# A change to a kernel

A Trainium2 kernel in raw Bass. Each change is traced through the code before it is run; then its result is given, and at the end why.

## The inputs

From the reference program:

~~~python
D_MODEL = 1024
BATCH = 1
SEQ = 256
DEPTH = 2
DEC_BATCH = 8
DEC_SEQ = 1
PAST_LEN = 1024
PAGE_SIZE = 128
N_A_LAYERS = DEPTH // 2
N_B_LAYERS = DEPTH - N_A_LAYERS
D_PLE = 256
D_FF = 2816
EPS = 1e-6
SSM_EXPAND = 2
D_INNER = SSM_EXPAND * D_MODEL
SSM_HEAD_DIM = 64
SSM_HEADS = D_INNER // SSM_HEAD_DIM
SSM_GROUPS = 8
HEADS_PER_GROUP = SSM_HEADS // SSM_GROUPS
D_STATE = 128
CONV_W = 4
CONV_DIM = D_INNER + 2 * SSM_GROUPS * D_STATE
SSD_CHUNK = 128
ATT_HEAD_DIM = 64
ATT_HEADS = D_MODEL // ATT_HEAD_DIM
ATT_KV_HEADS = 4
ATT_GROUP = ATT_HEADS // ATT_KV_HEADS
WINDOW = 128
Q_BLOCK = 128
ROPE_THETA = 10000.0
kernel_name = "yoco_mamba2_swa_sink_macaron_decoder_step"
F32 = jnp.float32
~~~

The reference program's inputs, by name, type and shape:

~~~text
x_prompt: float32 [1, 256, 1024]
x_sample: float32 [8, 1, 1024]
state_ssm: float32 [1, 8, 32, 64, 128]
state_conv: float32 [1, 8, 3, 4096]
cache_k: float32 [8, 128, 4, 64]
cache_v: float32 [8, 128, 4, 64]
p_prompt: float32 [2, 1, 256, 256]
p_sample: float32 [2, 8, 1, 256]
ffn1_norm: float32 [2, 1024]
ffn1_wi: float32 [2, 1024, 5632]
ffn1_wo: float32 [2, 2816, 1024]
mix_norm: float32 [2, 1024]
ffn2_norm: float32 [2, 1024]
ffn2_wi: float32 [2, 1024, 5632]
ffn2_wo: float32 [2, 2816, 1024]
ple_norm: float32 [2, 1024]
ple_gate: float32 [2, 1024, 1024]
ple_proj: float32 [2, 256, 1024]
ssm_in: float32 [1, 1024, 6176]
ssm_conv_w: float32 [1, 4, 4096]
ssm_conv_b: float32 [1, 4096]
ssm_dt_bias: float32 [1, 32]
ssm_a_log: float32 [1, 32]
ssm_d: float32 [1, 32]
ssm_norm: float32 [1, 2048]
ssm_out: float32 [1, 2048, 1024]
kv_norm: float32 [1024]
w_kv: float32 [1024, 512]
k_norm: float32 [64]
w_q: float32 [1, 1024, 1024]
q_norm: float32 [1, 64]
attn_sinks: float32 [1, 16]
w_o: float32 [1, 1024, 1024]
~~~

## The kernel

This version passes the check below. Parts that the changes do not touch are left out, as marked.

~~~python
from contextlib import ExitStack
import numpy as np
import concourse.bass as bass
from concourse import mybir
F32 = mybir.dt.float32
F32R = mybir.dt.float32r
ACT = mybir.ActivationFunctionType
ALU = mybir.AluOpType
AX = mybir.AxisListType
P = 128
D = 1024
KT = D // P
T = 256
SEQS = 8
N = T + SEQS
FT = 2816 // P
EPS = 1e-6
HEADS = 32
XT = 16
G = 8
CT = 32
WINDOW = 128
AH = 16
RING = 4
# ... lines 25 to 32 left out
A0, _a = {}, 0
for _name, _n in STAGES:
    A0[_name] = _a
# ... lines 36 to 42 left out
HREADY = {"f1o0": 0, "sout": FT, "f2o0": FT + XT, "f1o1": 2 * FT + XT, "o": 3 * FT + XT, "f2o1": 3 * FT + XT + 8}
HEAD_TILES, HEAD_BATCH = 10, 5
C_ID, C_TRI, C_ONE, C_BLK, C_ROT, C_COS, C_SIN, C_MASK = 0, 128, 256, 384, 512, 640, 640 + N, 640 + 2 * N
C_IND, C_SEL = C_MASK + 384, C_MASK + 388
C_EPS = C_SEL + G
C_WIN = C_EPS + 1
NC_ = C_WIN + 38
G_F1, G_MIX, G_F2, G_PLE, G_KV = 0, 16, 32, 48, 64
# ... lines 51 to 64 stand in the diff
                 y_out, ssm_p, conv_p, kv_p, ssm_s, conv_s, k_old, v_old, kv_new):
    dtx_rows = nc.dram_tensor("dtx_rows", (SEQS, XT * P), F32, kind="Internal").ap()
    with ExitStack() as ctx:
        def sb(name, shape, dt=F32):
            return ctx.enter_context(nc.sbuf_tensor(name, shape, dt))
        def sem(name):
            return ctx.enter_context(nc.semaphore(name))
# ... lines 72 to 78 left out
        with nc.sbuf_tensor("h0", [P, 4, XT * P], F32) as h0buf_:
            h0buf = [h0buf_[:, b, :] for b in range(4)]
        hh = sb("hh", [P, FT, N], F32R)
        hl = sb("hl", [P, FT, N], F32R)
        xact = sb("xact", [P, CT, N])
        with nc.sbuf_tensor("xh2", [P, KT, N], F32R) as xh2, nc.sbuf_tensor("xl2", [P, KT, N], F32R) as xl2:
            pass
        zs = sb("zs", [P, XT, N])
# ... lines 87 to 91 left out
        vs = sb("vs", [P, NV])
        avec = sb("avec", [P, 1])
        gsq = sb("gsq", [P, 2, N])
        small = sb("small", [P, 1024])
        bank = [ctx.enter_context(nc.psum_tensor(f"bank{b}", [P, 512], F32)) for b in range(8)]
        ident, tri, ones = cs[:, C_ID:C_ID + P], cs[:, C_TRI:C_TRI + P], cs[:, C_ONE:C_ONE + P]
        eps = cs[:, C_EPS:C_EPS + 1]
# ... lines 99 to 105 left out
        a_free = sem("a_free")
# ... lines 107 to 116 left out
        hh_ready = sem("hh_ready")
        hl_ready = sem("hl_ready")
# ... lines 119 to 125 left out
        dve_step = sem("dve_step")
# ... lines 127 to 134 left out
        dt_d_step = sem("dt_d_step")
        dt_a_step = sem("dt_a_step")
        dec_sum = sem("dec_sum")
        dec_act = sem("dec_act")
        pre_p = sem("pre_p")
        pre_d = sem("pre_d")
        pre_a = sem("pre_a")
# ... lines 142 to 144 left out
        h0_landed = [sem(f"h0_landed{b}") for b in range(4)]
        h0_used = sem("h0_used")
        y_dec = sem("y_dec")
# ... lines 148 to 159 left out
        z_silu = sem("z_silu")
        gated = sem("gated")
        gated_sq = sem("gated_sq")
        gated_sum = sem("gated_sum")
        gated_var = sem("gated_var")
        gated_std = sem("gated_std")
        gn_ready = sem("gn_ready")
        st_out = [sem("st_out0"), sem("st_out1")]
        conv_out = sem("conv_out")
# ... lines 169 to 190 left out
        s_max = sem("s_max")
        s_exp = sem("s_exp")
        s_prob = sem("s_prob")
        p_tr = sem("p_tr")
# ... lines 195 to 200 stand in the diff
        o_ = N
        dtT = [small[:, o_ + 32 * c:o_ + 32 * c + 32] for c in range(2)]
        o_ += 64
        da4 = [small[:, o_ + P * c:o_ + P * c + P] for c in range(2)]
        tok = sb("tok", [P, 2, 3, HEADS])
        da_bc = sb("da_bc", [P, SEQS, HEADS])
        da_d = sb("da_d", [P, XT, SEQS])
        dt_d = sb("dt_d", [P, XT, SEQS])
        dtx_d = sb("dtx_d", [P, XT, SEQS])
        bc_d = sb("bc_d", [P, G, SEQS])
        b_d = sb("b_d", [P, G, SEQS])
        c_d = sb("c_d", [P, G, SEQS])
        t1d = sb("t1d", [P, XT, SEQS])
        state = sb("state", [P, 2, 256])
        decraw = sb("decraw", [P, CT, SEQS])
        tail = sb("tail", [P, CT, 3])
        zf = zs[:, :, :].rearrange("p k n -> p (k n)")
        convs = zf[:, 8 * N:8 * N + 768].rearrange("p (k w s) -> p k w s", k=CT, w=3)
        dgl = zf[0:64, 12 * N:12 * N + 256].rearrange("p (s h) -> p s h", s=SEQS)
        cwork = zf[:, 13 * N:13 * N + 256].rearrange("p (k s) -> p k s", k=CT)
        csum = xact[:, :, T:N]
# ... lines 222 to 226 left out
        cum4 = hl[:, 17, 0:2 * P]
# ... lines 228 to 253 left out
        def link(eng, step, count, ins):
            count[0] += 1
            ins.then_inc(step, 1)
            eng.wait_ge(step, count[0])
# ... lines 258 to 278 left out
        def _(pe):
# ... lines 280 to 285 left out
            def unit_a(stage, i, j, b_wait=None, x_wait=False, rh=xh, rl=xl, kv_wait=False, banks=4):
                u, _, s = unit(U0[stage], i, j)
                out = bank[(A0[stage] + j) % banks]
                pe.wait_ge(lo_ready, u + 1)
                pe.wait_ge(a_free, A0[stage] + j + 4 * i + 5 - banks)
                if b_wait is not None:
                    pe.wait_ge(b_free, 8 * b_wait + (A0[stage] + j) % 4 + 1)
                for k in range(KT):
                    if x_wait:
                        pe.wait_ge(xl_ready, XREADY[stage] + k + 1)
                    if kv_wait:
                        pe.wait_ge(kvl_ready, k + 1)
                    mm = split_products(out[:, 0:N], s, k, rh[:, k, :], rl[:, k, :], k == 0, k == KT - 1)
                mm.then_inc(unit_used, 1)
# ... lines 300 to 343 left out
            def decode_scores(q, kp):
# ... lines 345 to 349 left out
                for b in range(2):
                    hs = slice(64 * b, 64 * b + 64)
                    c_ = 8 * q + 4 * kp
                    mm = pe.matmul(bank[b][:, c_:c_ + 4], kc[hs, kp, q, :], qf[hs, 4 * kp:4 * kp + 4, T + q], start=True, stop=True)
                if q == SEQS - 1 and kp == 1:
                    mm.then_inc(dec_p, 1)
            def decode_values(q):
                if q == 0:
                    pe.wait_ge(dec_d, 4)
                for kp in range(2):
                    for b in range(2):
                        c_ = 8 * q + 4 * kp
                        mm = pe.matmul(bank[0][64 * b:64 * b + 64, c_:c_ + 4], vc[:, q, 64 * (2 * kp + b):64 * (2 * kp + b) + 64],
# ... lines 363 to 386 left out
            def unit_b(stage, u, s, kt, where, order, first, hready):
# ... lines 388 to 391 left out
                for m in order:
# ... lines 393 to 396 left out
                    mm = split_products(bank[m][:, 0:N], s, m, rh, rl, first, False)
                mm.then_inc(unit_used, 1)
            def stage_b(stage, n, after):
# ... lines 400 to 411 left out
                pe.wait_ge(hl_ready, h0_ + n)
                for m in range(KT):
                    for j in (n - 2, n - 1):
                        mm = split_products(bank[m][:, 0:N], (U0[stage] + j) % RING, m, hh[:, j, :], hl[:, j, :], False, j == n - 1)
                    if m < KT - 1:
                        mm.then_inc(b_done, 1)
                mm.then_inc(unit_used, 2)
            def embed(stage, layer):
                pe.wait_ge(pl_ready, layer + 1)
                for j in range(2):
                    u, _, s = unit(U0[stage], 0, j)
                    pe.wait_ge(lo_ready, u + 1)
                    for m in range(4):
                        a = A0[stage] + 4 * j + m
                        pe.wait_ge(a_free, a + 1)
                        for k in range(2):
                            mm = split_products(bank[a % 4][:, 0:N], s, 2 * m + k, ph[:, k, :], pl[:, k, :], k == 0, k == 1)
                        mm.then_inc(unit_used if m == 3 else pj_done, 1)
            def chunk_in(k):
# ... lines 431 to 436 left out
                pe.transpose(bank[4][:, 256:384], xact[:, 2 * g, r], ident)
                pe.transpose(bank[4][:, 384:512], xact[:, 2 * g + 1, r], ident).then_inc(ssd_in, 1)
                pe.wait_ge(ssd_sel, k + 1)
                if k > 0:
                    pe.wait_ge(ssd_exp, k)
                pe.matmul(bank[5][:, 0:512], diffLg[k % 2], diffR[c], start=True, stop=False)
                pe.matmul(bank[5][:, 0:512], ident_r, mask_r.unsqueeze(1).to_broadcast([P, 4, P]), start=False, stop=True).then_inc(ssd_diff, 1)
            def chunk_out(k):
# ... lines 445 to 451 stand in the diff
                for h in range(4):
                    pe.matmul(yb[64 * (h % 2):64 * (h % 2) + 64, 256 * (h // 2) + 128 * c:256 * (h // 2) + 128 * c + 128],
                              xdt[k % 2][:, 64 * h:64 * h + 64], Dm[k % 2][:, 128 * h:128 * h + 128],
                              start=h < 2, stop=c == 0, skip_group_check=True)
                if k > 0:
                    pe.wait_ge(ssd_carry, k)
                mm = pe.matmul(bank[3][:, 0:256], cbb[k % 2][:, 128:256], xte[k % 2], start=True, stop=True)
                if c == 1:
                    mm = pe.matmul(bank[3][:, 256:512], xact[:, 24 + g, 128:256], h1, start=True, stop=True)
                mm.then_inc(ssd_part, 1)
            def add_inter(g):
                pe.wait_ge(ssd_isc, g + 1)
                for n_ in range(2):
                    mm = pe.matmul(bank[6 + g % 2][:, 256 * n_ + 128:256 * n_ + 256], isc[:, 128 * n_:128 * n_ + 128], ident,
                                   start=False, stop=True, skip_group_check=True)
                mm.then_inc(ssd_tr, 1)
            def decode_state(q):
                pe.wait_ge(h0_landed[q % 4], 16 * (q // 4 + 1))
                for j in range(XT):
                    mm = pe.matmul(bank[2][:, 8 * j + q:8 * j + q + 1], h0buf[q % 4][:, 128 * j:128 * j + 128],
# ... lines 472 to 510 stand in the diff
                if 0 <= k < 2 * G:
                    chunk_in(k)
                if 0 <= k - 3 < 2 * G and k % 2 == 1:
                    add_inter((k - 3) // 2)
                if 0 <= k - 1 < 2 * G:
# ... lines 516 to 527 stand in the diff
            embed("pp0", 0)
            stage_b("f2o0", FT, "pg0")
            first_units_p("pg0", 2)
            ffn_in("f1i1", None, rh=xh2, rl=xl2)
            for j in range(4):
                unit_a("kv", 0, j, kv_wait=(j == 0))
            stage_b("f1o1", FT, "q")
            for t in range(HEAD_TILES + 6):
                if t < KT:
                    unit_a("q", 0, t, 3 if t < 4 else None, x_wait=(t == 0))
                if t == 0:
                    pe.wait_ge(b_free, 8 * 4)
                    for c in range(2):
                        for n_ in range(2):
                            mm = pe.transpose(bank[7][:, 256 * c + 128 * n_:256 * c + 128 * n_ + 128], vf[:, n_, 128 * c:128 * c + 128], ident)
                    mm.then_inc(v_tr, 1)
# ... lines 544 to 554 left out
            def scores(e):
                t, b = e // 2, e % 2
                hs = slice(64 * b, 64 * b + 64)
# ... lines 558 to 563 left out
                pe.matmul(bank[4 + b][:, 128:384], qf[hs, t, 128:256], k[:, 0:256], start=True, stop=True).then_inc(s_done, 1)
            def transposes(e):
# ... lines 566 to 568 left out
                for n_ in range(3):
                    mm = pe.transpose(bank[6 + e % 2][:, 128 * n_:128 * n_ + 128], sm[e % 3][:, 128 * n_:128 * n_ + 128], ident)
                mm.then_inc(p_tr, 1)
            def weighted_sum(e):
                t, b = e // 2, e % 2
                pe.wait_ge(p_read, e + 1)
                if t >= 2 and b == 0:
                    pe.wait_ge(hl_ready, HREADY["o"] + t - 1)
                ob = bank[2 + t % 2][64 * b:64 * b + 64, :]
                v_ = slice(64 * (2 * (t // 4) + b), 64 * (2 * (t // 4) + b) + 64)
                pe.matmul(ob[:, 0:128], vtok[:, 0, v_], pT_[e % 2][:, 0:128], start=True, stop=True)
                pe.matmul(ob[:, 128:256], vtok[:, 0, v_], pT_[e % 2][:, 128:256], start=True, stop=False)
                pe.matmul(ob[:, 128:256], vtok[:, 1, v_], pT_[e % 2][:, 256:384], start=False, stop=True).then_inc(pv_done, 1)
# ... lines 582 to 584 left out
            for e in range(AH + 3):
                if 0 <= e - 2 < AH:
                    transposes(e - 2)
                if 0 <= e - 3:
                    weighted_sum(e - 3)
# ... lines 590 to 596 stand in the diff
            stage_b("f2o1", FT, "pg1")
            first_units_p("pg1", 5)
        @block.scalar
        def _(act):
            steps = [0]
            def round_unit(u, q, s):
                act.wait_ge(raw_landed[s], q * 16 + 16)
                act.wait_ge(unit_used, u + 1)
                act.activation(whi[:, s, :], raw[:, s, :], ACT.Copy).then_inc(hi_ready, 1)
            def ahead(stage, i, j):
                if U0[stage] + RING + j < NU:
                    round_unit(*unit(U0[stage] + RING, i, j))
# ... lines 609 to 616 left out
            def high_x(m, gain, xh=xh):
                act.activation(xh[:, m, :], x[:, m, :], ACT.Copy, scale=vs[:, gain + m:gain + m + 1]).then_inc(xh_ready, 1)
            def square_x(m):
                act.activation(sq3[:, m, :], x[:, m, :], ACT.Square).then_inc(sq_ready, 1)
# ... lines 621 to 663 left out
            def gates(gate, layer, gain):
                root(gate)
                for j in range(KT + 2):
                    if j < KT:
                        ahead(gate, 0, j)
                        act.wait_ge(a_free, A0[gate] + j + 1 + 4)
# ... lines 670 to 673 left out
            def split_p(layer):
                act.wait_ge(p_landed, 16 * (layer + 1))
                act.activation(ph[:, :, :], gsq[:, :, :], ACT.Copy).then_inc(ph_ready, 1)
            def head_square(n_, tile, a):
                act.wait_ge(a_free, a + 1 + 4)
                if n_ < 2:
                    act.wait_ge(hl_ready, HREADY["o"])
                else:
                    act.wait_ge(head_sum, n_ - 1)
                act.activation(aw[:, n_ % 2, :], tile, ACT.Square).then_inc(head_sq, 1)
            def head_root(batch):
# ... lines 685 to 687 left out
                act.activation(aw[0:20, 3, :], bank[5][0:20, 0:N], ACT.Sqrt, scale=1.0 / 64, bias=eps[0:20]).then_inc(head_std, 1)
# ... lines 689 to 697 left out
            ahead_all("f1o0", FT)
            split_x(G_MIX, 0, "f1o0", FT)
            ahead("sin", 0, 0)
            root("sin")
# ... lines 702 to 707 stand in the diff
                one = (lambda a: a[:, p, :]) if isinstance(i, int) else (lambda a: a[:, bass.ds(tile, 1), :].rearrange("p a n -> p (a n)"))
                act.activation(one(xact)[:, 0:T], xraw[:, p, 3:259], ACT.Identity, scale=cw3(i, p, tile), bias=cb(i, p, tile)).then_inc(conv_first, 1)
            def cw3(i, p, tile):
                c = V_CW + 3 * CT
                return vs[:, c + p:c + p + 1] if isinstance(i, int) else vs[:, bass.ds(tile + c, 1)]
            def cb(i, p, tile):
                return vs[:, V_CB + p:V_CB + p + 1] if isinstance(i, int) else vs[:, bass.ds(tile + V_CB, 1)]
            def conv_silu(i, p, tile):
                t_ = xact[:, p, 0:T] if isinstance(i, int) else xact[:, bass.ds(tile, 1), 0:T].rearrange("p a n -> p (a n)")
                act.activation(t_, t_, ACT.Silu).then_inc(conv_act, 1)
            def conv_body(i, j0):
                for p in range(4):
                    ahead("sin", *((0, j0 + p) if isinstance(i, int) else (i - 1, j0 + p)))
                    first = isinstance(i, int) and p == 0
                    if not first:
                        act.wait_ge(conv_sum, 3 * (i * 4) + 3 * p)
                    tap_last(i, p, i * 4 + p)
                    if not first:
                        conv_silu(i, p - 1, i * 4 + (p - 1))
            conv_body(0, 1)
            with act.Fori(1, CT // 4) as i:
# ... lines 729 to 758 stand in the diff
                if 0 <= k < 2 * G:
                    if k + 1 < 2 * G:
                        select(k + 1)
                    act.wait_ge(ssd_diff, k + 1)
                    if k >= 2:
                        act.wait_ge(ssd_part, k - 1)
                    act.activation(Dm[k % 2], bank[5][:, 0:512], ACT.Exp).then_inc(ssd_exp, 1)
                if s_ in NORM_AT:
                    g = NORM_AT.index(s_)
# ... lines 768 to 786 stand in the diff
            act.wait_ge(gated_sum, 8)
            act.dma_start(gsq[:, :, :], pT[0]).then_inc(p_landed, 16)
            ffn_in("f2i0", "f2o0", 1, lambda: split_p(0))
# ... lines 790 to 794 left out
            def kv_high():
                for m in range(KT):
                    act.activation(xh[:, m, :], x[:, m, :], ACT.Copy, scale=vs[:, G_KV + m:G_KV + m + 1]).then_inc(kvh_ready, 1)
# ... lines 798 to 811 left out
            def decode_exp():
                act.wait_ge(dec_a_go, 1)
                act.activation(dP, dS, ACT.Exp, bias=dm[:, 1:2], accum_out=dm[:, 2:3])
                act.activation(dm[:, 3:4], dm[:, 1:2], ACT.Exp, bias=vs[:, V_SINKD:V_SINKD + 1]).then_inc(dec_a, 1)
# ... lines 816 to 847 left out
        def _(dve):
            steps = [0]
# ... lines 850 to 852 left out
            def ahead(stage, i, j):
                if U0[stage] + RING + j < NU:
                    low_unit(*unit(U0[stage] + RING, i, j))
# ... lines 856 to 884 left out
            def take(dst, stage, j, i=0, cols=slice(0, N), signal=True, banks=4):
                dve.wait_ge(unit_used, U0[stage] + j + 4 * i + 1 + RING)
                ins = dve.tensor_tensor(dst, bank[(A0[stage] + j) % banks][:, cols], rstd[:, cols], ALU.mult)
                return ins.then_inc(a_free, 1) if signal else ins
# ... lines 889 to 988 left out
            t_, e_, m_, r_, s_, s2_, a_ = (zs[0:64, k, :] for k in range(7))
# ... lines 990 to 992 left out
            dve.wait_ge(unit_used, U0["sin"] + 1 + RING)
            dve.tensor_tensor(t_, bank[A0["sin"] % 4][0:64, 0:N], rstd[0:64, :], ALU.mult).then_inc(a_free, 1)
            dve.wait_ge(a_free, A0["sin"] + 1 + 4)
# ... lines 996 to 1001 left out
            dt_step(dve.tensor_tensor(s_, e_, r_, ALU.mult))
            dt_step(dve.tensor_tensor(s2_, s_, s_, ALU.mult))
            dt_step(dve.tensor_scalar(a_, s2_, 1.0 / 17, None, ALU.mult))
            for k in (15, 13, 11, 9, 7, 5, 3):
                dt_step(dve.scalar_tensor_tensor(out=a_, in0=a_, scalar=1.0 / k, in1=s2_, op0=ALU.add, op1=ALU.mult))
            dt_step(dve.scalar_tensor_tensor(out=a_, in0=a_, scalar=1.0, in1=s_, op0=ALU.add, op1=ALU.mult))
            dt_step(dve.scalar_tensor_tensor(out=a_, in0=a_, scalar=2.0, in1=m_, op0=ALU.mult, op1=ALU.add))
# ... lines 1009 to 1014 stand in the diff
                    i_ = i - 1
                    dst = decraw[:, bass.ds(tile, 1), :].rearrange("p a n -> p (a n)")
                else:
                    i_ = 0
                    dst = decraw[:, tile, :]
                take(xraw[:, p, 3:259], "sin", j, i_, slice(0, T), signal=False).then_inc(conv_raw, 1)
                take(dst, "sin", j, i_, slice(T, N))
            def conv_taps(i, p):
                tile = p if i is None else i * 4 + p
                fixed = i is None or isinstance(i, int)
                xr = xraw[:, p % 4, :]
                out = xact[:, tile, 0:T] if fixed else xact[:, bass.ds(tile, 1), 0:T].rearrange("p a n -> p (a n)")
                tl = tail[:, tile, :] if fixed else tail[:, bass.ds(tile, 1), :].rearrange("p a n -> p (a n)")
                dve.wait_ge(conv_first, tile + 1)
                dve.tensor_copy(tl, xr[:, T:T + 3])
                for k in range(3):
                    w = vs[:, V_CW + CT * k + tile:V_CW + CT * k + tile + 1] if fixed else vs[:, bass.ds(tile + (V_CW + CT * k), 1)]
                    if k > 0:
                        dve.wait_ge(conv_sum, tile * 3 + k)
                    dve.scalar_tensor_tensor(out=out, in0=xr[:, k:k + T], scalar=w, in1=out, op0=ALU.mult, op1=ALU.add).then_inc(conv_sum, 1)
            def conv_body(i, j0):
                for p in range(4):
                    conv_in(i, p, j0 + p)
                    if p > 0 or not isinstance(i, int):
# ... lines 1039 to 1087 stand in the diff
                ind = lambda n0, n1: cs[n0:n1, C_IND:C_IND + 4].unsqueeze(2).to_broadcast([n1 - n0, 4, P])
                cum_ = cum4[:, P * c:P * c + P].bitcast(F32)
                dve.tensor_tensor(R[0:64], cum_[0:64].unsqueeze(1).to_broadcast([64, 4, P]), ind(0, 64), ALU.mult)
                dve.tensor_copy(R[64:128], ind(64, 128))
# ... lines 1092 to 1110 stand in the diff
                link(dve, dve_step, steps, dve.tensor_tensor(t1d[:, :, :], bank[2][:, 0:128].rearrange("p (k s) -> p k s", k=XT), da_d[:, :, :], ALU.mult))
                link(dve, dve_step, steps, dve.tensor_tensor(dt_d[:, :, :].rearrange("p (g t) s -> p g t s", g=G), bc_d[:, :, :].unsqueeze(2).to_broadcast([P, G, 2, SEQS]),
                                                             dtx_d[:, :, :].rearrange("p (g t) s -> p g t s", g=G), ALU.mult))
                link(dve, dve_step, steps, dve.tensor_tensor(t1d[:, :, :], t1d[:, :, :], dt_d[:, :, :], ALU.add))
                xd = xact[:, 0:XT, T:N]
                link(dve, dve_step, steps, dve.tensor_tensor(xd, xd, vs[:, V_D:V_D + XT].unsqueeze(2).to_broadcast([P, XT, SEQS]), ALU.mult))
                dve.tensor_tensor(xd, xd, t1d[:, :, :], ALU.add).then_inc(y_dec, 1)
# ... lines 1118 to 1121 left out
            def chunk_in(k):
# ... lines 1123 to 1130 left out
                dve.tensor_tensor(by_head(xte[k % 2]), by_head(bank[4][:, 256:512]), heads(tok[:, c, 1, 4 * g:4 * g + 4]), ALU.mult).then_inc(ssd_read, 1)
            def carry(k):
# ... lines 1133 to 1139 left out
                dve.tensor_tensor(by_head(isc), by_head(bank[3][:, 256:512]), heads(tok[:, 1, 0, 4 * g:4 * g + 4]), ALU.mult).then_inc(ssd_isc, 1)
# ... lines 1141 to 1143 left out
                dve.tensor_tensor(state[:, g % 2, :], h1, bank[3][:, 0:256], ALU.add).then_inc(ssd_carry, 1)
            def decay(k):
                dve.wait_ge(ssd_exp, k + 1)
                dve.wait_ge(ssd_read, k + 1)
                dve.tensor_tensor(by_head(Dm[k % 2]), by_head(Dm[k % 2]), cbb[k % 2][:, 0:128].unsqueeze(1).to_broadcast([P, 4, P]), ALU.mult).then_inc(ssd_mm, 1)
            def finish(g):
                dve.wait_ge(ssd_tr, g + 1)
                for n_ in range(2):
                    xt_ = xact[:, 2 * g + n_, 0:T]
                    ins = dve.scalar_tensor_tensor(out=xt_, in0=xt_, scalar=vs[:, V_D + 2 * g + n_:V_D + 2 * g + n_ + 1],
                                                   in1=bank[6 + g % 2][:, 256 * n_:256 * n_ + 256], op0=ALU.mult, op1=ALU.add)
# ... lines 1155 to 1170 stand in the diff
                if 0 <= k - 3 < 2 * G and k % 2 == 1:
                    finish((k - 3) // 2)
                if 0 <= k < 2 * G:
# ... lines 1174 to 1189 stand in the diff
                    ins.then_inc(dtx_row, 1)
            ahead_all("sout", XT)
            add_b("sout", XT, 1.0, G_F2, "f2i0")
            ffn_in("f2i0", "f2o0", 1, lambda: low_p(0))
# ... lines 1194 to 1222 left out
            def decode_step(n_):
# ... lines 1224 to 1239 left out
                else:
                    for b in range(2):
                        hs = slice(64 * b, 64 * b + 64)
# ... lines 1243 to 1245 left out
                        ins = dve.tensor_tensor(o32[hs].rearrange("p (k i) s -> p s k i", k=2), od3,
# ... lines 1247 to 1271 left out
            for e in range(AH + 4):
# ... lines 1273 to 1289 left out
                if e >= 5 and e % 2 == 1:
                    t = (e - 5) // 2
                    dve.wait_ge(hh_ready, HREADY["o"] + t + 1)
                    dve.tensor_tensor(hl[:, t, 0:T], bank[2 + t % 2][:, 0:T], hh[:, t, 0:T].bitcast(F32), ALU.subtract).then_inc(hl_ready, 1)
# ... lines 1294 to 1301 left out
        def _(pool):
            steps = [0]
            def add_squares(stage):
# ... lines 1305 to 1308 left out
                pool.tensor_tensor(two(0), two(0), two(2), ALU.add).then_inc(sq_pair, 1)
                pool.wait_ge(sq_ready, first + 8)
                pool.tensor_tensor(two(4), two(4), two(6), ALU.add).then_inc(sq_pair, 1)
                pool.wait_ge(sq_pair, n + 2)
                pool.tensor_tensor(two(0), two(0), two(4), ALU.add).then_inc(sq_pair, 1)
                pool.wait_ge(sq_pair, n + 3)
                pool.tensor_tensor(sq3[:, 0, :], sq3[:, 0, :], sq3[:, 1, :], ALU.add).then_inc(sq_pair, 1)
# ... lines 1316 to 1318 left out
            add_squares("sin")
            pool.wait_ge(sums_done, 2)
            for q in range(4):
                pool.dma_start(h0buf[q], ssm0[q]).then_inc(h0_landed[q], 16)
            pool.wait_ge(dec_sum, 1)
            pool.wait_ge(conv_sum, 3 * CT)
# ... lines 1325 to 1336 stand in the diff
            pool.wait_ge(pre_a, 3)
            pool.wait_ge(ssd_y, G)
            for q in range(SEQS):
                if q > 0:
                    pool.wait_ge(late_out, 16 * q)
                pool.dma_start(lateA, ssm0[q]).then_inc(late_in[0], 16)
                pool.dma_start(lateB, dtx_rows[q:q + 1, :].to_broadcast([P, XT * P])).then_inc(late_in[1], 16)
# ... lines 1344 to 1352 left out
            pool.wait_ge(gn_ready, XT)
# ... lines 1354 to 1362 left out
            pool.dma_start(kv_new[0], kf[:, :, T:N]).then_inc(kv_out, 16)
            pool.dma_start(kv_new[1], vf[:, :, T:N]).then_inc(kv_out, 16)
# ... lines 1365 to 1435 left out
    ssm0 = a["state_ssm"][0].transpose(0, 3, 1, 2).reshape(SEQS, P, XT * P)
# ... lines 1437 to 1444 left out
    ins = {k: nc.dram_tensor(k, v_.shape, mybir.dt.from_np(v_.dtype), kind="ExternalInput").ap() for k, v_ in arrays.items()}
# ... lines 1446 to 1463 left out
~~~

## The check

Each version is built for the chip and then run in the instruction-level simulator with its race detector on. The run must end, and the outputs must be finite and agree with the reference within bounds. A version can fail by a data race, a semaphore race, a deadlock, NaN or inf, wrong values, a read of memory that it has not written, or a refusal by the build. The simulator fills memory that was never written with NaN and refuses most reads of bytes that still belong to an earlier tile. The race detector takes semaphore waits and drains, with what follows from them, as order. Queue order serves between TensorE's matmuls and transposes, except in the row-tile case below; on another engine it does not order a compute instruction's write after an earlier compute instruction's read, whatever the distance. It also counts as data races, when nothing orders them, two engines on one PSUM bank and 32-partition quadrant, reads included; two matmuls from different row tiles of one tiling mode into one bank and quadrant; and two Pool instructions in which different Q7 cores both read or both write the same 16 partitions, the cores being counted from each operand's start partition. A wait on an engine's compute instruction covers its earlier compute instructions. Most reads of SBUF or PSUM bytes last written under another tensor's name are refused, padding included.

## Change 1, to the kernel above

~~~diff
--- before.py
+++ after.py
@@ -51,14 +51,15 @@
 V_CW, V_CB, V_D, V_NG, V_ALOG, V_DTB, V_KN, V_QN, V_SINKD, V_SINK = 72, 200, 232, 248, 264, 265, 266, 267, 268, 269
 NV = 269 + AH
 DT_STEPS = 18
-CHUNK0 = 3
-H0_AT = 2
-NORM_AT = [11, 12, 13, 14, 16, 17, 19, 21]
+CHUNK0 = 1
+H0_AT = 7
+NORM_AT = [12, 13, 14, 15, 16, 17, 18, 19]
 ROOT_AFTER = {1: (0, 2), 3: (2, 4), 5: (4, 6), 6: (6, 7), 7: (7, 8)}
-APPLY_AT = [13, 14, 15, 16, 18, 19, 20, 21]
-Z_AT = list(range(12)) + [15, 16, 17, 18]
-SILU_AT = {9: (0, 8), 16: (8, 12), 19: (12, 16)}
-SLOTS = NORM_AT[-1] + 1
+APPLY_AT = [15, 16, 17, 18, 18, 19, 20, 20]
+Z_AT = list(range(12)) + [13, 14, 15, 16]
+SILU_AT = {9: (0, 8), 15: (8, 12), 17: (12, 16)}
+DEC_AT = 17
+SLOTS = 21
 def unit(base, i, j):
     return base + j + 4 * i, (base + j) // RING + i, (base + j) % RING
 def trunk_kernel(nc, weights, xT, pT, cst, vec, convst, ssm0, kcT, vc_in, ck, cv,
@@ -195,6 +196,9 @@
         p_read = sem("p_read")
         dec_o = sem("dec_o")
         dec_l = sem("dec_l")
+        dn_d = sem("dn_d")
+        dn_a = sem("dn_a")
+        dn_p = sem("dn_p")
         pv_done = sem("pv_done")
         block = ctx.enter_context(nc.Block())
         dd = small[0:64, 0:N]
@@ -445,7 +449,7 @@
                 g, c = k // 2, k % 2
                 yb = bank[6 + g % 2]
                 pe.wait_ge(ssd_mm, k + 1)
-                if k == 0:
+                if k == 2:
                     pe.wait_ge(pre_d, 6)
                 if g >= 2 and c == 0:
                     pe.wait_ge(ssd_y, g - 1)
@@ -472,39 +476,41 @@
                                    c_d[:, j // 2, q:q + 1], start=True, stop=True)
                 mm.then_inc(h0_used, 1)
             def norm_sums(g):
+                if g == 0:
+                    pe.wait_ge(pre_d, 6)
                 pe.wait_ge(gated_sq, g + 1)
                 if g > 0:
                     pe.wait_ge(gated_var, g)
-                pe.matmul(bank[2][:, 0:N], ones, gsq[:, 0, :], start=True, stop=False)
-                pe.matmul(bank[2][:, 0:N], ones, gsq[:, 1, :], start=False, stop=True).then_inc(gated_sum, 1)
+                pe.matmul(bank[1][:, 0:T], ones, gsq[:, 0, 0:T], start=True, stop=False)
+                pe.matmul(bank[1][:, 0:T], ones, gsq[:, 1, 0:T], start=False, stop=True).then_inc(gated_sum, 1)
             ffn_in("f1i0", None)
             stage_b("f1o0", FT, "sin")
             first_units("sin", 5, 0)
+            pe.wait_ge(dt_d_step, DT_STEPS)
+            pe.transpose(bank[4][:, 0:64], dd[:, 0:128], ident[0:64, 0:64])
+            pe.transpose(bank[4][:, 64:128], dd[:, 128:256], ident[0:64, 0:64]).then_inc(pre_p, 1)
+            pe.wait_ge(pre_d, 1)
+            for c in range(2):
+                dta = da4[c][:, 0:HEADS]
+                pe.matmul(bank[5][:, 64 * c:64 * c + 32], tri, dta, start=True, stop=True)
+                pe.matmul(bank[5][:, 64 * c + 32:64 * c + 64], ones, dta, start=True, stop=True)
+                mm = pe.matmul(bank[6][:, 128 * c:128 * c + 128], da4[c], tri, start=True, stop=True)
+            mm.then_inc(pre_p, 1)
             with pe.Fori(0, 7) as i:
                 for j in range(5, 9):
                     unit_a("sin", i, j)
             def z_unit(s_):
                 if s_ in Z_AT:
-                    unit_a("sin", 0, 33 + Z_AT.index(s_), banks=2)
-            pe.transpose(bank[4][:, 0:64], dd[:, 0:128], ident[0:64, 0:64])
-            pe.transpose(bank[4][:, 64:128], dd[:, 128:256], ident[0:64, 0:64]).then_inc(pre_p, 1)
-            z_unit(0)
-            pe.wait_ge(pre_d, 1)
-            for c in range(2):
-                dta = da4[c][:, 0:HEADS]
-                pe.matmul(bank[5][:, 64 * c:64 * c + 32], tri, dta, start=True, stop=True)
-                pe.matmul(bank[5][:, 64 * c + 32:64 * c + 64], ones, dta, start=True, stop=True)
-                mm = pe.matmul(bank[2][:, 128 * c:128 * c + 128], da4[c], tri, start=True, stop=True)
-            mm.then_inc(pre_p, 1)
-            z_unit(1)
-            pe.wait_ge(pre_d, 3)
-            pe.wait_ge(a_free, A0["sin"] + 33 + 4)
-            pe.matmul(bank[7][:, 0:256], ones[32:64, :], dgl[32:64], start=True, stop=True)
-            pe.matmul(bank[6][:, 0:256], ones[0:32, :], dgl[0:32], start=True, stop=True)
-            pe.matmul(bank[3][:, 0:64], ones, bc_d[:, :, :], start=True, stop=True).then_inc(pre_p, 1)
-            pe.wait_ge(pre_d, 5)
-            for s_ in range(2, SLOTS):
+                    unit_a("sin", 0, 33 + Z_AT.index(s_), banks=1)
+            for s_ in range(SLOTS):
                 z_unit(s_)
+                if s_ == 3:
+                    pe.wait_ge(pre_d, 5)
+                    pe.matmul(bank[7][:, 0:256], ones[32:64, :], dgl[32:64], start=True, stop=True)
+                    pe.matmul(bank[2][:, 0:256], ones[0:32, :], dgl[0:32], start=True, stop=True)
+                    pe.matmul(bank[1][:, 0:64], ones, bc_d[:, :, :], start=True, stop=True).then_inc(pre_p, 1)
+                if s_ == H0_AT:
+                    pe.wait_ge(pre_d, 6)
                 if 0 <= s_ - H0_AT < SEQS:
                     decode_state(s_ - H0_AT)
                 k = s_ - CHUNK0
@@ -516,12 +522,18 @@
                     chunk_out(k - 1)
                 if s_ in NORM_AT:
                     norm_sums(NORM_AT.index(s_))
-                if s_ == SLOTS - 2:
+                if s_ == DEC_AT + 1:
+                    pe.wait_ge(dn_a, 1)
+                    sq_ = t1d[:, :, :].rearrange("p (g t) s -> p g t s", g=G)
+                    pe.matmul(bank[2][:, 0:64], ones, sq_[:, :, 0, :], start=True, stop=False)
+                    pe.matmul(bank[2][:, 0:64], ones, sq_[:, :, 1, :], start=False, stop=True).then_inc(dn_p, 1)
+                if s_ == SLOTS - 1:
                     pe.wait_ge(ssd_y, G)
                     for j in range(XT):
                         mm = pe.transpose(bank[3 + j // 4][0:SEQS, 128 * (j % 4):128 * (j % 4) + 128], dtx_d[:, j, :], ident)
                     mm.then_inc(dtx_tr, 1)
             pe.wait_ge(gated_var, G)
+            pe.wait_ge(dec_l, 1)
             pe.wait_ge(dtx_row, 1)
             stage_b("sout", XT, "f2i0")
             ffn_in("f2i0", 1)
@@ -590,7 +602,7 @@
                 if e + 2 < AH:
                     scores(e + 2)
                 decode_step(e)
-            pe.wait_ge(dec_l, 1)
+            pe.wait_ge(dec_l, 2)
             stage_b("o", 8, "f2i1")
             ffn_in("f2i1", 4)
             embed("pp1", 1)
@@ -702,6 +714,10 @@
             act.activation(avec[0:32, :], vs[0:32, V_ALOG:V_ALOG + 1], ACT.Exp).then_inc(dt_a_step, 1)
             act.wait_ge(dt_d_step, 2)
             act.activation(zs[0:64, 1, :], zs[0:64, 1, :], ACT.Exp).then_inc(dt_a_step, 1)
+            act.wait_ge(pre_p, 2)
+            act.activation(cum4, bank[6][:, 0:256], ACT.Copy).then_inc(pre_a, 1)
+            act.wait_ge(pre_d, 2)
+            act.activation(tok[:, :, :, :], tok[:, :, :, :], ACT.Exp).then_inc(pre_a, 1)
             act.preload_act_table(ACT.Silu)
             def tap_last(i, p, tile):
                 act.wait_ge(conv_raw, tile + 1)
@@ -729,30 +745,26 @@
                 conv_body(i, 5)
             act.wait_ge(conv_sum, 3 * CT)
             act.activation(xact[:, CT - 1, 0:T], xact[:, CT - 1, 0:T], ACT.Silu).then_inc(conv_act, 1)
-            act.wait_ge(dec_sum, 1)
-            act.activation(csum, csum, ACT.Silu).then_inc(dec_act, 1)
-            ahead("sin", 0, 33)
-            act.wait_ge(pre_p, 2)
-            act.activation(cum4, bank[2][:, 0:256], ACT.Copy).then_inc(pre_a, 1)
-            act.wait_ge(pre_d, 4)
-            act.activation(tok[:, :, :, :], tok[:, :, :, :], ACT.Exp).then_inc(pre_a, 1)
-            ahead("sin", 0, 34)
             def select(k):
                 g, c = k // 2, k % 2
                 if k >= 2:
                     act.wait_ge(ssd_diff, k - 1)
                 act.activation(diffLg[k % 2], diffL[c].bitcast(F32), ACT.Copy, scale=cs[:, C_SEL + g:C_SEL + g + 1]).then_inc(ssd_sel, 1)
-            act.wait_ge(pre_d, 5)
+            act.wait_ge(pre_d, 3)
             select(0)
-            act.wait_ge(pre_d, 6)
-            act.activation(da_d[:, :, :], da_d[:, :, :], ACT.Exp)
-            act.activation(da_bc[:, :, :], da_bc[:, :, :], ACT.Exp).then_inc(pre_a, 1)
             def zsilu(t0, t1):
                 act.wait_ge(a_free, A0["sin"] + 33 + t1 + 4)
                 act.activation(zs[:, t0:t1, :], zs[:, t0:t1, :], ACT.Silu).then_inc(z_silu, 1)
-            for s_ in range(2, SLOTS):
+            for s_ in range(SLOTS):
                 if s_ in Z_AT:
                     ahead("sin", 0, 33 + Z_AT.index(s_))
+                if s_ == 0:
+                    act.wait_ge(dec_sum, 1)
+                    act.activation(csum, csum, ACT.Silu).then_inc(dec_act, 1)
+                if s_ == 4:
+                    act.wait_ge(pre_d, 6)
+                    act.activation(da_d[:, :, :], da_d[:, :, :], ACT.Exp)
+                    act.activation(da_bc[:, :, :], da_bc[:, :, :], ACT.Exp).then_inc(pre_a, 1)
                 if s_ in SILU_AT:
                     zsilu(*SILU_AT[s_])
                 k = s_ - CHUNK0
@@ -768,19 +780,28 @@
                     act.wait_ge(gated, g + 1)
                     if g > 0:
                         act.wait_ge(gated_sum, g)
-                    act.activation(gsq[:, :, :], zs[:, 2 * g:2 * g + 2, :], ACT.Square).then_inc(gated_sq, 1)
+                    act.activation(gsq[:, :, 0:T], zs[:, 2 * g:2 * g + 2, 0:T], ACT.Square).then_inc(gated_sq, 1)
                     act.wait_ge(gated_sum, g + 1)
-                    act.activation(xact[:, 2 * g, :], bank[2][:, 0:N], ACT.Identity, scale=1.0 / 256, bias=eps).then_inc(gated_var, 1)
+                    act.activation(xact[:, 2 * g, 0:T], bank[1][:, 0:T], ACT.Identity, scale=1.0 / 256, bias=eps).then_inc(gated_var, 1)
                     if g in ROOT_AFTER:
                         g0, g1 = ROOT_AFTER[g]
                         act.wait_ge(gated_var, g + 1)
-                        v_ = xact[:, 2 * g0:2 * g1 - 1:2, :]
+                        v_ = xact[:, 2 * g0:2 * g1 - 1:2, 0:T]
                         act.activation(v_, v_, ACT.Sqrt).then_inc(gated_std, 1)
-                if s_ in APPLY_AT:
-                    g = APPLY_AT.index(s_)
+                for g in [g for g in range(G) if APPLY_AT[g] == s_]:
+                    act.wait_ge(h0_used, SEQS)
                     for t in (2 * g, 2 * g + 1):
                         act.wait_ge(gn_ready, t + 1)
-                        act.activation(hh[:, t, :], zs[:, t, :], ACT.Copy).then_inc(hh_ready, 1)
+                        act.activation(hh[:, t, 0:T], zs[:, t, 0:T], ACT.Copy).then_inc(hh_ready, 1)
+                if s_ == DEC_AT + 1:
+                    act.wait_ge(dn_d, 1)
+                    act.activation(t1d[:, :, :], zs[:, :, T:N], ACT.Square).then_inc(dn_a, 1)
+                if s_ == DEC_AT + 2:
+                    act.wait_ge(dn_p, 1)
+                    act.activation(c_d[:, :, :], bank[2][:, 0:64], ACT.Sqrt, scale=1.0 / 256, bias=eps).then_inc(dn_a, 1)
+                if s_ == DEC_AT + 3:
+                    act.wait_ge(dn_d, 2)
+                    act.activation(hh[:, 0:XT, T:N], zs[:, :, T:N], ACT.Copy).then_inc(dn_a, 1)
             ahead_all("sout", XT)
             act.wait_ge(dtx_out, 16)
             split_x(G_F2, 1, "sout", XT)
@@ -1009,6 +1030,16 @@
             link(dve, dve_step, steps, dve.tensor_scalar(avec[0:32, :], avec[0:32, :], -1.0, None, ALU.mult))
             dt_step(dve.tensor_scalar(dd, a_, avec[0:64, :], None, ALU.mult))
             assert n_dt[0] == DT_STEPS
+            dve.wait_ge(pre_p, 1)
+            for c in range(2):
+                dve.tensor_copy(dtT[c], bank[4][:, 64 * c + 32:64 * c + 64])
+                ins = dve.tensor_copy(da4[c].rearrange("p (k h) -> p k h", k=4), bank[4][:, 64 * c:64 * c + 32].unsqueeze(1).to_broadcast([P, 4, HEADS]))
+            ins.then_inc(pre_d, 1)
+            dve.wait_ge(pre_p, 2)
+            cum_ps = bank[5][:, 0:128].rearrange("p (c k h) -> p c k h", c=2, k=2)
+            dve.tensor_copy(tok[:, :, 0, :], cum_ps[:, :, 0, :])
+            link(dve, dve_step, steps, dve.tensor_copy(tok[:, :, 2, :], cum_ps[:, :, 1, :]))
+            dve.tensor_tensor(tok[:, :, 1, :], tok[:, :, 2, :], tok[:, :, 0, :], ALU.subtract).then_inc(pre_d, 1)
             def conv_in(i, p, j):
                 tile = i * 4 + p
                 if not isinstance(i, int):
@@ -1039,49 +1070,11 @@
                         conv_taps(i, p - 1)
                     ahead("sin", *((0, j0 + p) if isinstance(i, int) else (i - 1, j0 + p)))
             conv_body(0, 1)
-            with dve.Fori(1, CT // 4) as i:
-                conv_body(i, 5)
-            conv_taps(None, CT - 1)
-            dve.wait_ge(pre_p, 1)
-            for c in range(2):
-                dve.tensor_copy(dtT[c], bank[4][:, 64 * c + 32:64 * c + 64])
-                ins = dve.tensor_copy(da4[c].rearrange("p (k h) -> p k h", k=4), bank[4][:, 64 * c:64 * c + 32].unsqueeze(1).to_broadcast([P, 4, HEADS]))
-            ins.then_inc(pre_d, 1)
-            for k in (0, 32):
-                ins = dve.tensor_tensor(dgl[k:k + 32], ident[k:k + 32, k:k + 32].unsqueeze(1).to_broadcast([32, SEQS, HEADS]),
-                                        dd[k:k + 32, T:N].unsqueeze(2).to_broadcast([32, SEQS, HEADS]), ALU.mult)
-            ins.then_inc(pre_d, 1)
-            cw_ = lambda k: vs[:, V_CW + CT * k:V_CW + CT * k + CT].unsqueeze(2).to_broadcast([P, CT, SEQS])
-            link(dve, dve_step, steps, dve.tensor_tensor(csum, decraw[:, :, :], cw_(3), ALU.mult))
-            link(dve, dve_step, steps, dve.tensor_tensor(csum, csum, vs[:, V_CB:V_CB + CT].unsqueeze(2).to_broadcast([P, CT, SEQS]), ALU.add))
-            for k in range(3):
-                link(dve, dve_step, steps, dve.tensor_tensor(cwork, convs[:, :, k, :], cw_(k), ALU.mult))
-                ins = dve.tensor_tensor(csum, csum, cwork, ALU.add)
-                if k < 2:
-                    link(dve, dve_step, steps, ins)
-            ins.then_inc(dec_sum, 1)
-            def z_take(s_):
-                if s_ == 8:
-                    dve.wait_ge(conv_out, 48)
-                if s_ in Z_AT:
-                    t = Z_AT.index(s_)
-                    take(zs[:, t, :], "sin", 33 + t, banks=2)
-                    ahead("sin", 0, 33 + t)
-            z_take(0)
-            dve.wait_ge(dec_act, 1)
-            dve.tensor_copy(b_d[:, :, :], xact[:, 16:24, T:N])
-            link(dve, dve_step, steps, dve.tensor_copy(c_d[:, :, :], xact[:, 24:32, T:N]))
-            dve.tensor_tensor(bc_d[:, :, :], b_d[:, :, :], c_d[:, :, :], ALU.mult).then_inc(pre_d, 1)
-            dve.wait_ge(pre_p, 2)
-            cum_ps = bank[5][:, 0:128].rearrange("p (c k h) -> p c k h", c=2, k=2)
-            dve.tensor_copy(tok[:, :, 0, :], cum_ps[:, :, 0, :])
-            link(dve, dve_step, steps, dve.tensor_copy(tok[:, :, 2, :], cum_ps[:, :, 1, :]))
-            dve.tensor_tensor(tok[:, :, 1, :], tok[:, :, 2, :], tok[:, :, 0, :], ALU.subtract).then_inc(pre_d, 1)
             dve.tensor_copy(ident_r, ident)
             dve.tensor_scalar(mask_r, tri, -1.0, 1e30, ALU.add, ALU.mult)
             dve.wait_ge(pre_a, 1)
             for k in (32, 96):
-                ins = dve.tensor_tensor(cum4[k:k + 32], bank[2][k:k + 32, 0:256], cum4[k:k + 32].bitcast(F32), ALU.subtract)
+                ins = dve.tensor_tensor(cum4[k:k + 32], bank[6][k:k + 32, 0:256], cum4[k:k + 32].bitcast(F32), ALU.subtract)
             link(dve, dve_step, steps, ins)
             for c in range(2):
                 R = diffR[c].rearrange("p (k l) -> p k l", k=4)
@@ -1092,19 +1085,48 @@
                 dve.tensor_copy(diffL[c][0:64], ones[0:64])
                 ins = dve.tensor_scalar(diffL[c][64:128], cum_[64:128], -1.0, None, ALU.mult)
             ins.then_inc(pre_d, 1)
-            z_take(1)
             dve.wait_ge(pre_a, 2)
             dve.tensor_tensor(tok[:, :, 1, :], tok[:, :, 1, :], small[:, N:N + 64].rearrange("p (c h) -> p c h", c=2), ALU.mult).then_inc(tok_ready, 1)
-            dve.wait_ge(pre_p, 3)
-            for b in range(2):
-                hs = slice(64 * b, 64 * b + 64)
-                spread = lambda ps: ps[hs, 0:256].rearrange("p (s k b) -> p b k s", s=SEQS, b=2)[:, b]
-                dve.tensor_copy(da_d[hs, :, :], spread(bank[6]))
-                ins = dve.tensor_copy(dt_d[hs, :, :], spread(bank[7]))
-            link(dve, dve_step, steps, ins)
-            dve.tensor_tensor(dtx_d[:, :, :], xact[:, 0:16, T:N], dt_d[:, :, :], ALU.mult)
-            dve.tensor_copy(bc_d[:, :, :], bank[3][:, 0:64])
-            dve.tensor_copy(da_bc[:, :, :], bank[6][:, 0:256]).then_inc(pre_d, 1)
+            with dve.Fori(1, CT // 4) as i:
+                conv_body(i, 5)
+            conv_taps(None, CT - 1)
+            def decode_conv():
+                cw_ = lambda k: vs[:, V_CW + CT * k:V_CW + CT * k + CT].unsqueeze(2).to_broadcast([P, CT, SEQS])
+                link(dve, dve_step, steps, dve.tensor_tensor(csum, decraw[:, :, :], cw_(3), ALU.mult))
+                link(dve, dve_step, steps, dve.tensor_tensor(csum, csum, vs[:, V_CB:V_CB + CT].unsqueeze(2).to_broadcast([P, CT, SEQS]), ALU.add))
+                for k in range(3):
+                    link(dve, dve_step, steps, dve.tensor_tensor(cwork, convs[:, :, k, :], cw_(k), ALU.mult))
+                    ins = dve.tensor_tensor(csum, csum, cwork, ALU.add)
+                    if k < 2:
+                        link(dve, dve_step, steps, ins)
+                ins.then_inc(dec_sum, 1)
+                for k in (0, 32):
+                    ins = dve.tensor_tensor(dgl[k:k + 32], ident[k:k + 32, k:k + 32].unsqueeze(1).to_broadcast([32, SEQS, HEADS]),
+                                            dd[k:k + 32, T:N].unsqueeze(2).to_broadcast([32, SEQS, HEADS]), ALU.mult)
+                ins.then_inc(pre_d, 1)
+            def decode_bc():
+                dve.wait_ge(dec_act, 1)
+                dve.tensor_copy(b_d[:, :, :], xact[:, 16:24, T:N])
+                link(dve, dve_step, steps, dve.tensor_copy(c_d[:, :, :], xact[:, 24:32, T:N]))
+                dve.tensor_tensor(bc_d[:, :, :], b_d[:, :, :], c_d[:, :, :], ALU.mult).then_inc(pre_d, 1)
+            def decode_spread():
+                dve.wait_ge(pre_p, 3)
+                for b in range(2):
+                    hs = slice(64 * b, 64 * b + 64)
+                    spread = lambda ps: ps[hs, 0:256].rearrange("p (s k b) -> p b k s", s=SEQS, b=2)[:, b]
+                    dve.tensor_copy(da_d[hs, :, :], spread(bank[2]))
+                    ins = dve.tensor_copy(dt_d[hs, :, :], spread(bank[7]))
+                link(dve, dve_step, steps, ins)
+                dve.tensor_tensor(dtx_d[:, :, :], xact[:, 0:16, T:N], dt_d[:, :, :], ALU.mult)
+                dve.tensor_copy(bc_d[:, :, :], bank[1][:, 0:64])
+                dve.tensor_copy(da_bc[:, :, :], bank[2][:, 0:256]).then_inc(pre_d, 1)
+            def z_take(s_):
+                if s_ == 7:
+                    dve.wait_ge(conv_out, 48)
+                if s_ in Z_AT:
+                    t = Z_AT.index(s_)
+                    take(zs[:, t, :], "sin", 33 + t, banks=1)
+                    ahead("sin", 0, 33 + t)
             def decode_y():
                 dve.wait_ge(h0_used, 8)
                 dve.wait_ge(pre_a, 3)
@@ -1155,16 +1177,14 @@
                 ins.then_inc(ssd_y, 1)
             def low_z(t):
                 dve.wait_ge(hh_ready, HREADY["sout"] + t + 1)
-                dve.tensor_tensor(hl[:, t, :], zs[:, t, :], hh[:, t, :].bitcast(F32), ALU.subtract).then_inc(hl_ready, 1)
-            for s_ in range(2, SLOTS):
+                dve.tensor_tensor(hl[:, t, 0:T], zs[:, t, 0:T], hh[:, t, 0:T].bitcast(F32), ALU.subtract).then_inc(hl_ready, 1)
+            for s_ in range(SLOTS):
                 z_take(s_)
-                if s_ == H0_AT + SEQS:
-                    decode_y()
                 if s_ in NORM_AT:
                     g = NORM_AT.index(s_)
                     dve.wait_ge(z_silu, 1 + (g > 3) + (g > 5))
                     dve.wait_ge(ssd_y, g + 1)
-                    dve.tensor_tensor(zs[:, 2 * g:2 * g + 2, :], zs[:, 2 * g:2 * g + 2, :], xact[:, 2 * g:2 * g + 2, :], ALU.mult).then_inc(gated, 1)
+                    dve.tensor_tensor(zs[:, 2 * g:2 * g + 2, 0:T], zs[:, 2 * g:2 * g + 2, 0:T], xact[:, 2 * g:2 * g + 2, 0:T], ALU.mult).then_inc(gated, 1)
                 k = s_ - CHUNK0
                 if 0 <= k < 2 * G:
                     chunk_in(k)
@@ -1174,16 +1194,34 @@
                     decay(k)
                 if 0 <= k - 1 < 2 * G:
                     carry(k - 1)
-                if s_ in APPLY_AT:
-                    g = APPLY_AT.index(s_)
+                if s_ == 0:
+                    decode_conv()
+                if s_ == 1:
+                    decode_bc()
+                if s_ == 3:
+                    decode_spread()
+                if s_ == DEC_AT:
+                    decode_y()
+                    dve.wait_ge(y_dec, 1)
+                    dve.wait_ge(z_silu, 3)
+                    dve.tensor_tensor(zs[:, :, T:N], zs[:, :, T:N], xact[:, 0:XT, T:N], ALU.mult).then_inc(dn_d, 1)
+                for g in [g for g in range(G) if APPLY_AT[g] == s_]:
                     dve.wait_ge(gated_std, [g >= g0 for g0, _ in ROOT_AFTER.values()].count(True))
-                    link(dve, dve_step, steps, dve.reciprocal(xact[:, 2 * g, :], xact[:, 2 * g, :]))
+                    link(dve, dve_step, steps, dve.reciprocal(xact[:, 2 * g, 0:T], xact[:, 2 * g, 0:T]))
                     for t in (2 * g, 2 * g + 1):
-                        dve.scalar_tensor_tensor(out=zs[:, t, :], in0=zs[:, t, :], scalar=vs[:, V_NG + t:V_NG + t + 1],
-                                                 in1=xact[:, 2 * g, :], op0=ALU.mult, op1=ALU.mult).then_inc(gn_ready, 1)
+                        dve.scalar_tensor_tensor(out=zs[:, t, 0:T], in0=zs[:, t, 0:T], scalar=vs[:, V_NG + t:V_NG + t + 1],
+                                                 in1=xact[:, 2 * g, 0:T], op0=ALU.mult, op1=ALU.mult).then_inc(gn_ready, 1)
                     low_z(2 * g)
                     low_z(2 * g + 1)
-                if s_ == SLOTS - 2:
+                if s_ == SLOTS - 1:
+                    zd = zs[:, :, T:N]
+                    dve.wait_ge(dn_a, 2)
+                    link(dve, dve_step, steps, dve.reciprocal(c_d[:, :, :], c_d[:, :, :]))
+                    link(dve, dve_step, steps, dve.tensor_tensor(zd, zd, vs[:, V_NG:V_NG + XT].unsqueeze(2).to_broadcast([P, XT, SEQS]), ALU.mult))
+                    zg = zd.rearrange("p (g t) s -> p g t s", g=G)
+                    dve.tensor_tensor(zg, zg, c_d[:, :, :].unsqueeze(2).to_broadcast([P, G, 2, SEQS]), ALU.mult).then_inc(dn_d, 1)
+                    dve.wait_ge(dn_a, 3)
+                    dve.tensor_tensor(hl[:, 0:XT, T:N], zd, hh[:, 0:XT, T:N].bitcast(F32), ALU.subtract).then_inc(dec_l, 1)
                     dve.wait_ge(dtx_tr, 1)
                     for n_ in range(4):
                         ins = dve.tensor_copy(dtxt[:, 512 * n_:512 * n_ + 512], bank[3 + n_][0:SEQS, :])
@@ -1325,12 +1363,13 @@
             pool.dma_start(conv_p, tail[:, :, :]).then_inc(conv_out, 16)
             pool.dma_start(conv_s[:, :, 0:2, :], convs[:, :, 1:3, :]).then_inc(conv_out, 16)
             pool.dma_start(conv_s[:, :, 2, :], decraw[:, :, :]).then_inc(conv_out, 16)
-            for q in range(4, SEQS):
-                pool.wait_ge(h0_used, q - 3)
-                pool.dma_start(h0buf[q % 4], ssm0[q]).then_inc(h0_landed[q % 4], 16)
             for g in range(G):
                 pool.wait_ge(ssd_carry, 2 * g + 2)
                 pool.dma_start(ssm_p[:, 256 * g:256 * g + 256], state[:, g % 2, :]).then_inc(st_out[g % 2], 16)
+                if g in (2, 3):
+                    for q in (2 * g, 2 * g + 1):
+                        pool.wait_ge(h0_used, q - 3)
+                        pool.dma_start(h0buf[q % 4], ssm0[q]).then_inc(h0_landed[q % 4], 16)
             pool.wait_ge(dtx_row, 1)
             pool.dma_start(dtx_rows, dtxt).then_inc(dtx_out, 16)
             pool.wait_ge(dtx_out, 16)
~~~

### Trace

1. The diff in order.
   - Constants: `CHUNK0=1`, `H0_AT=7`, new `NORM_AT`, `APPLY_AT`, `Z_AT`, `SILU_AT`, `DEC_AT=17`, `SLOTS=21`.
   - Semaphores `dn_d`, `dn_a`, `dn_p` are added.
   - PE: the `pre_d` 6 wait moves from k=0 to k=2. Norm sums go to bank 1, columns 0:T. The dt transposes and cumulative sums (banks 4, 5, 6) move before the conv loop. z units use `banks=1`. The decode spread matmuls go to banks 7, 2, 1 at slot 3. A decode norm sum goes to bank 2 at slot 18. `dec_l` is waited at 1, and later at 2.
   - ACT: `cum4` and the `tok` Exp move before conv. csum Silu moves to slot 0, da Exp to slot 4. Norm work is limited to 0:T, with decode steps at slots 18, 19, 20.
   - DVE: dt and diff preparation surround `conv_body(0, 1)`. The decode pieces sit at slots 0, 1, 3, 17, 20.
   - Pool: h0 refills move inside the `ssd_carry` loop.

2. Counts of `pre_d`. DVE increments: dtT/da4 1, tok 2, diffL 3, dgl 4, bc_d 5, spread 6. PE waits 1, then 5 at slot 3, then 6. ACT waits 2 before the tok Exp, 3 before `select(0)`, 6 at slot 4. Each number names the intended producer. `pre_a` is cum4 1, tok 2, da 3; `pre_p` is 1, 2, 3. Each semaphore has a single incrementing engine.

3. Can the early block deadlock? PE waits `dt_d_step` 18, transposes (`pre_p` 1), waits `pre_d` 1, sums (`pre_p` 2). ACT has issued both dt Exps before `act.wait_ge(pre_p, 2)`. DVE finishes the dt steps before `dve.wait_ge(pre_p, 1)`. `conv_body(0, 1)` starts its prefetches at j=1, so DVE's j=0 prefetch stands in earlier left-out lines and PE's fifth unit is fed. No cycle appears.

4. Are banks 4, 5, 6 free that early? They held f1o0 outputs. Step 18 of DVE follows its reads of them and a `take` with `rstd`, which depends on ACT's root. Bank 4 is read by DVE before any later write (`pre_d` 1). Bank 5 is next written after `ssd_sel` 1, which follows `pre_d` 3. Bank 6 is read by ACT, then by DVE after `pre_a` 1, and next written by `chunk_out(0)` behind `ssd_mm` 1. No bank has two unordered engines.

5. z units. With `banks=1` unit j waits `a_free >= A0+j+4`, the value left by the take of unit j-1. `take` reads `bank[... % 1]`, bank 0 too. Unit 33 waits A0+37, so all conv takes from banks 1, 2, 3 are finished. t=0..11 go in slots 0..11 and t=12..15 in slots 13..16. Row 8 (convs) is overwritten at slot 8 after `conv_out` 48; rows 12 (dgl) and 13 (cwork) only at slots 13 and 14, after `pre_p` 3.

6. Chunks now start at slot 1, before `pre_d` 5. Does PE read xact before its Silu? Unit 34 needs the unit prefetched by `ahead` j=30; ACT issues that in i=7, p=1, after Silu of tile 27. Chunk 0 uses tiles 0, 1, 16, 24. The low half is DVE's and its wait on the high half is left out, as are the first waits of `chunk_in`. By slot 3 `pre_d` 5 covers all Silus. The printed lines show no early read.

7. Slot 3 matmuls write banks 7, 2, 1. Bank 7 is next written by `chunk_out(2)` at slot 4, with `if k == 2: pe.wait_ge(pre_d, 6)`. Bank 2 is next written by `decode_state` at slot 7 after `pre_d` 6. Bank 1 is next written by `norm_sums(0)`, also after `pre_d` 6. The K=32 row tiles go to different banks, so there is no row-tile conflict. DVE reaches the spread at slot 3, and ACT's slot 4 wait follows it without needing a later DVE slot.

8. Refills. At g=2 Pool waits `ssd_carry` 6 (DVE slot 7), then `h0_used` 1 and 2 (PE slots 7, 8). At g=3 it waits carry 8 (slot 9), then used 3 and 4 (slots 9, 10). `decode_state(4)` is at slot 11, `decode_state(6)` at slot 13. The ring on `state` needs g=3's output only around carry of g=5, slot 13. No cycle.

9. h0 and hh share bytes: h0 is 4·2048·4 = 32768 B, hh is 22·264·4 = 23232 B, so h0 reaches hl up to byte 9536, just into row 9. Could an applied hh row overwrite a live h0 buffer? The first apply is slot 15 and `act.wait_ge(h0_used, SEQS)` stands before it; the eighth use is slot 14. `low_z` follows `hh_ready`. Closed.

10. Norm schedule. `finish(g)` falls in slots 4, 6, ..., 18. Gates at 12..19: g=6 at 18 (finished 16), g=7 at 19 (finished 18). `z_silu` 1, 2, 3 come at slots 9, 15, 17; t=15 is taken at 16. Roots follow norms 1, 3, 5, 6, 7 at slots 13, 15, 17, 18, 19. Applies: g0 at 15, g2 at 17, g3 and g4 at 18, g7 at 20. Each root is in an earlier slot. With two groups in one slot, ACT and DVE alternate gn_ready and hh_ready in the same g order.

11. Decode norm. At slot 17 DVE reads bank 2 after `h0_used` 8, waits `y_dec` and `z_silu` 3, gates, `dn_d` 1. ACT squares into `t1d` after that; its earlier reader is covered. PE waits `dn_a` 1 and sums into bank 2. ACT waits `dn_p` 1 and writes `c_d`, whose PE readers that wait covers. DVE waits `dn_a` 2, linked reciprocal and gain, `dn_d` 2; ACT copies to hh, `dn_a` 3; DVE subtracts, `dec_l` 1. PE waits it before sout. The scale 1/256 matches the 256-wide groups. All channels' T:N columns have been through Silu and conv.

12. Operands. The Sqrt reads 64 PSUM columns into a [P, 8, 8] output, equal in elements; DVE copies already have that form. The Trainium skill lets ScalarE read PSUM. Strided `sq_[:, :, 0, :]` moves 64 fp32 columns. gsq columns T:N are not read by the narrower sums, and the pT DMA rewrites the full tile.

13. Early writers of cum4 (hl row 17), diffR, diffL, mask now coexist with `xraw` during conv. The places of `xraw`, diffR and dtxt are left out; no printed line shows an overlap. dtT and da4 end at small column 584 and dd ends at 264, so they are disjoint.

14. End of slots: transposes of `dtx_d` go to banks 3..6 after `ssd_y` 8, past the last finish; bank 2 is not among them. sout waits `gated_var` 8, `dec_l` 1 and `dtx_row`, which cover banks 0..7. The second `dec_l` wait is raised to 2, matching the added increment.

15. Weighing: every traced place closes. The riskiest new access is the reuse of banks 1, 2, 7 after the slot 3 matmuls, closed by the `pre_d` 6 waits; the residual doubt is hidden aliasing during conv. The forecast is a pass.

Verdict before the run: it passes the check (chance of passing: 72 in 100).

### Result

The version passed the check.

## Why change 1 passed

A near version failed with a data race:

~~~text
RaceCondition: Single-core race (core 0)
WRITE(hl) without proper synchronization with prior op WRITE(h0) that updates h0_landed2 to 32, but this WRITE only waited on h0_landed2 >= 16. The prior op is SDMA packets on SWDGE queue 0 (qPoolDynamic) engines 0,1,2,3,4,5,6,7,8,9,10,11,12,13,14,15 (#16 on engine 0).
Prior Instruction I-9148 :  PL DMACopy wait:S[h0_used]>=3 out=[dt.float32@h0_set+4096:[[8192, 128], [1, 2048]]] in=[dt.float32@ssm0_set+1572864:[[2048, 128], [1, 2048]]] queue=qPoolDynamic mode=Copy oob_is_err=True cce_op=AluOpType.bypass single_packet=False ant_dge_precooked=False  update:S[h0_landed2]+=16
[cut]
~~~

From that version to this one:

~~~diff
--- before.py
+++ after.py
@@ -53,8 +53,8 @@
 DT_STEPS = 18
 CHUNK0 = 1
-H0_AT = 9
+H0_AT = 7
 NORM_AT = [12, 13, 14, 15, 16, 17, 18, 19]
 ROOT_AFTER = {1: (0, 2), 3: (2, 4), 5: (4, 6), 6: (6, 7), 7: (7, 8)}
-APPLY_AT = [14, 15, 16, 17, 18, 19, 20, 20]
+APPLY_AT = [15, 16, 17, 18, 18, 19, 20, 20]
 Z_AT = list(range(12)) + [13, 14, 15, 16]
 SILU_AT = {9: (0, 8), 15: (8, 12), 17: (12, 16)}
@@ -790,4 +790,5 @@
                         act.activation(v_, v_, ACT.Sqrt).then_inc(gated_std, 1)
                 for g in [g for g in range(G) if APPLY_AT[g] == s_]:
+                    act.wait_ge(h0_used, SEQS)
                     for t in (2 * g, 2 * g + 1):
                         act.wait_ge(gn_ready, t + 1)
@@ -1366,6 +1367,6 @@
                 pool.wait_ge(ssd_carry, 2 * g + 2)
                 pool.dma_start(ssm_p[:, 256 * g:256 * g + 256], state[:, g % 2, :]).then_inc(st_out[g % 2], 16)
-                if g in (3, 4):
-                    for q in (2 * g - 2, 2 * g - 1):
+                if g in (2, 3):
+                    for q in (2 * g, 2 * g + 1):
                         pool.wait_ge(h0_used, q - 3)
                         pool.dma_start(h0buf[q % 4], ssm0[q]).then_inc(h0_landed[q % 4], 16)
~~~

The easiest place to break is the memory shared by `h0`, `hh` and `hl`. `h0` takes 32768 B and `hh` 23232 B, so the last 9536 B of `h0` lie under `hl`. Buffer 2 spans bytes 16384 to 24575 and overlaps rows 0 and 1 of `hl`.

The near version had `H0_AT = 9` and a first apply at slot 14, but `decode_state(6)` ran at slot 15. `low_z` could therefore write `hl` before anything had waited for `h0_landed2` 32. The message names this pair: `WRITE(hl)` against I-9148, the load with `h0_used>=3`. Its source offset 1572864 is 6·262144, so q is 6.

Now the last `decode_state` is at slot 14 and the first apply at 15. Slot numbers order nothing across engines. Norm 1's chain reaches back to PE slot 13, which covers q = 6 but not q = 7. The chunk chain reaches further: before the first apply at slot 15, ACT waits `ssd_diff` 15 and DVE, in `decay(14)`, waits `ssd_exp` 15. Both follow PE's `chunk_in(14)` at slot 15, which stands after `decode_state(7)`. In the near version the same chain at slot 14 reached only `chunk_in(13)`, before `decode_state(6)`.

So the new schedule already orders all eight through the chunk semaphores, and `act.wait_ge(h0_used, SEQS)` before the `hh` copies states that order directly. Each use on PE follows its `h0_landed` wait, and `low_z` waits `hh_ready`. The wait without the earlier schedule, and the schedule without the wait, were not run.

The deciding rule here, as the message puts it: the overwriting write to `hl` must be ordered after the load that updates `h0_landed2` to 32, and a wait on 16 is not enough. The DMA skill page agrees that only the full increment means that the data has landed.

On a chip. No chip run of this version is shown, and a pass in the simulator leaves that open.

The trace in hindsight. The forecast was right. Step 9 decided it: it computed the overlap (32768, 23232, 9536 B), put the eighth use at slot 14, and closed the reuse with `act.wait_ge(h0_used, SEQS)` and `hh_ready`. Step 8's refill counts recompute correctly: carries 6 and 8, uses 1 to 4.

Step 15 ranked the reuse of banks 1, 2 and 7 as riskiest, while the near run broke at the memory of step 9.

Steps 6 and 13 left doubts on unprinted lines: the first waits of `chunk_in`, and where `xraw`, diffR and dtxt lie. The pass settles both for the simulator.

To carry over. When a schedule moves writes into a tensor that overlies a DMA buffer ring, compute which ring buffers it covers. Then find the wait that puts those writes after the last load and last use; the slot numbers alone do not do it.
